# A change to a kernel

A Trainium2 kernel in raw Bass. Each change is traced through the code before it is run; then its result is given, and at the end why.

## The inputs

From the reference program:

~~~python
D_MODEL = 1024
BATCH = 1
SEQ = 512
DEPTH = 1
MEM_LEN = 256
N_MIXERS = 4
GROUP_WIDTH = D_MODEL // N_MIXERS
N_HEADS = 4
HEAD_DIM = GROUP_WIDTH // N_HEADS
GLA_KEY_DIM = HEAD_DIM // 2
GLA_LOWRANK = 16
GLA_GATE_NORM = 16.0
GDN_CONV = 4
CHUNK = 64
ROPE_BASE = 10000.0
XATTN_HEADS = 4
XATTN_HEAD_DIM = D_MODEL // XATTN_HEADS
D_FF = 2816
FFN_CONV = 3
EPS = 1e-6
IN_SPLITS = (
    GROUP_WIDTH, GROUP_WIDTH, GROUP_WIDTH, GROUP_WIDTH,
    GROUP_WIDTH, GROUP_WIDTH, GROUP_WIDTH, N_HEADS, N_HEADS, GROUP_WIDTH,
    N_HEADS * GLA_KEY_DIM, N_HEADS * GLA_KEY_DIM, GROUP_WIDTH, GLA_LOWRANK, GROUP_WIDTH,
    GROUP_WIDTH, GROUP_WIDTH, GROUP_WIDTH, GROUP_WIDTH,
)
IN_WIDTH = sum(IN_SPLITS)
DEPTH_2 = 2
RNN_WIDTH = 1024
RNN_BLOCKS = 16
RNN_CONV = 4
LRU_C = 8.0
NSA_HEADS = 16
NSA_KV_HEADS = 4
HEAD_DIM_2 = 64
GQA_REP = NSA_HEADS // NSA_KV_HEADS
CMP_BLOCK = 32
CMP_STRIDE = 16
CMP_HIDDEN = 128
SLC_BLOCK = 64
SLC_TOPK = 4
WINDOW = 256
Q_CHUNK = 64
SC_CONV = 3
def setup_inputs(seed=0):
    out = dict(first_inputs(seed))
    for name, value in second_inputs(seed + 1).items():
        if name != "x":
            out[name + "_2"] = value
    return out
def setup_inputs(seed=0):
    import zlib
    import numpy as np
    out = dict(_drawn_inputs(seed))
    spreads = {}
    factors = {'gdn_norm_w': 6.518,
     'gla_gk_bias': 8.0,
     'gla_norm_w': 6.05,
     'hgrn_norm_w': 5.979,
     'xattn_norm_w': 8.0,
     'mem_norm_w': 8.0,
     'norm_ffn_post_2': 3.081,
     'lru_b_r_2': 8.0,
     'lru_b_i_2': 7.516,
     'cmp_pe_k_2': 32.809,
     'cmp_pe_v_2': 8.0,
     'sc_conv_b_2': 6.023,
     'ffn_conv_b_2': 3.478,
     'ffn_norm_w': 8.0}
    for name, (base, spread) in spreads.items():
        noise = np.random.default_rng([zlib.crc32(name.encode()), seed]).standard_normal(out[name].shape)
        drawn = base * np.exp(spread * noise) if base else spread * noise
        out[name] = __import__('jax').numpy.asarray(drawn.astype(out[name].dtype))
    for name, factor in factors.items():
        out[name] = (out[name] * factor).astype(out[name].dtype)
    return out
~~~

## The kernel

This version passes the check below. Parts that the changes do not touch are left out, as marked.

~~~python
from contextlib import ExitStack
import numpy as np
import concourse.bass as bass
from concourse import mybir
ALU = mybir.AluOpType
ACT = mybir.ActivationFunctionType
F32 = mybir.dt.float32
F32R = mybir.dt.float32r
U32 = mybir.dt.uint32
I32 = mybir.dt.int32
AX_X = mybir.AxisListType.X
P = 128
# ... lines 13 to 31 left out
BANKS = 8
PRODUCT_BANKS = 4
# ... lines 34 to 50 left out
    at, where = 0, {}
# ... lines 52 to 55 left out
def constants():
# ... lines 57 to 59 left out
    c["ident"] = np.eye(P)
    c["ones"] = np.ones((P, P))
# ... lines 62 to 115 left out
        self.engine, self.semaphore, self.count = engine, semaphore, 0
# ... lines 117 to 124 left out
def together(k, *stages):
    with k.nc.Block() as block:
        @block.sync
        def _(sp):
# ... lines 129 to 132 left out
        def _(pe):
# ... lines 134 to 137 left out
        def _(act):
# ... lines 139 to 142 left out
        def _(pool):
# ... lines 144 to 147 left out
        def _(dve):
# ... lines 149 to 155 left out
        self.psum = ctx.enter_context(nc.psum_tensor("psum", [P, BANKS, T], F32))
# ... lines 157 to 197 left out
    def const(self, name):
        for table, where in self.tables:
            if name in where:
                a, b = where[name]
                return table[:, a:b]
# ... lines 203 to 302 left out
class Root:
    def __init__(self, k, name, width=T):
        self.k, self.width = k, width
        self.summed, self.root, self.done = (k.sem(f"{name}_{s}") for s in ("summed", "root", "rstd"))
        self.bank, self.rstd = k.psum[:, BANKS - 1, 0:width], k.rstd[:, 0:width]
    def tensor(self):
        self.k.nc.tensor.matmul(self.bank, self.k.const("ones"), self.k.sum_sq[:, 0:self.width],
# ... lines 310 to 314 left out
    def scalar(self, act):
        act.wait_ge(self.summed, 1)
        self.k.nc.scalar.activation(self.rstd, self.bank, ACT.Sqrt, bias=self.k.const("eps"), scale=1.0 / D
# ... lines 318 to 320 left out
def edge(k, name, before, first_gain, gain=None, shift=None, then=None, y=None):
    nc = k.nc
    squared, added, out = (before.signals[s] for s in ("squared", "added", "out"))
    summed, rooted, inverted, spread, renewed, resquared, counted, scaled, shifted, steps, done = (
        k.sem(f"{name}_{s}") for s in ("summed", "rooted", "inverted", "spread", "renewed", "resquared", "counted",
                                       "scaled", "shifted", "steps", "done"))
    SUMS, SPREAD = 4, 2
    ones = k.const("ones")
    def spread_root(pe, i):
        pe.wait_ge(inverted, i + 1)
        for c in range(TT):
            last = nc.tensor.matmul(k.psum[:, SPREAD + i, c * P:(c + 1) * P],
                                    k.roots[:, i, c:c + 1].broadcast_to([P, P]), k.const("ident"),
                                    start=True, stop=True)
        last.then_inc(spread, 1)
    def tensor(pe):
        pe.wait_ge(added, KT - 1)
        for c in range(TT):
            nc.tensor.matmul(k.psum[:, SUMS + c, 0:P], k.sum_sq[:, c * P:(c + 1) * P], ones, start=True, stop=False)
        pe.wait_ge(squared, KT)
        for c in range(TT):
            last = nc.tensor.matmul(k.psum[:, SUMS + c, 0:P], k.squares[:, (KT - 1) % 2, c * P:(c + 1) * P],
                                    ones, start=False, stop=True)
# ... lines 344 to 349 left out
        for j in range(KT):
            pe.wait_ge(resquared, j + 1)
            for c in range(TT):
                last = nc.tensor.matmul(k.psum[:, SUMS + c, P:2 * P], k.squares[:, j % 2, c * P:(c + 1) * P], ones,
# ... lines 354 to 411 left out
def double_edge(k, name, before, first_gain, gain, shift, then):
# ... lines 413 to 415 left out
    summed, rooted, inverted, spread, renewed, scaled, shifted, steps, done = (
        k.sem(f"{name}_{s}") for s in ("summed", "rooted", "inverted", "spread", "renewed", "scaled", "shifted",
# ... lines 418 to 420 left out
    ones = k.const("ones")
    def spread_root(pe, i):
        pe.wait_ge(inverted, i + 1)
        for c in range(TT):
            last = nc.tensor.matmul(k.psum[:, SPREAD + i, c * P:(c + 1) * P],
                                    k.roots[:, i, c:c + 1].broadcast_to([P, P]), k.const("ident"),
                                    start=True, stop=True)
        last.then_inc(spread, 1)
    def tensor(pe):
        last = (KT - 1) % 2
        pe.wait_ge(added, KT - 1)
        for c in range(TT):
            nc.tensor.matmul(k.psum[:, SUMS + c, 0:P], k.sum_sq[:, c * P:(c + 1) * P], ones, start=True, stop=False)
        pe.wait_ge(squared, KT)
        for c in range(TT):
            end = nc.tensor.matmul(k.psum[:, SUMS + c, 0:P], k.squares[:, last, c * P:(c + 1) * P], ones,
# ... lines 437 to 440 left out
        for c in range(TT):
            nc.tensor.matmul(k.psum[:, SCALED, c * P:(c + 1) * P], k.rstd[:, c * P:(c + 1) * P], ones, start=True, stop=False)
            end = nc.tensor.matmul(k.psum[:, SCALED, c * P:(c + 1) * P], k.scaled_squares[:, last, c * P:(c + 1) * P], ones,
# ... lines 444 to 497 left out
def keep_busy(k, pe, n):
    for _ in range(n):
        k.nc.tensor.matmul(k.psum[:, 1, 0:P], k.const("ident"), k.const("ones"), start=True, stop=True)
# ... lines 501 to 528 left out
def memory_projections(k, norm, before):
# ... lines 530 to 533 left out
    bank = k.psum[:, BANKS - 1, :]
# ... lines 535 to 539 left out
    def tensor(pe):
        pe.wait_ge(norm.signals["added"], KT)
        nc.tensor.matmul(bank[:, 0:MEM], k.const("ones"), k.mem_sum, start=True, stop=True).then_inc(summed, 1)
# ... lines 543 to 546 left out
        nc.tensor.matmul(bank, k.const("ones"), k.sum_sq[:], start=True, stop=True).then_inc(att_summed, 1)
        k.product(pe, "mem_v", source, MEM, v_out, banks_free=(k_out, KT))
    def scalar(act):
        act.wait_ge(summed, 1)
        nc.scalar.activation(k.mem_rstd, bank[:, 0:MEM], ACT.Sqrt, bias=k.const("eps"), scale=1.0 / D
                             ).then_inc(rooted, 1)
        act.wait_ge(att_summed, 1)
        nc.scalar.activation(k.rstd, bank, ACT.Sqrt, bias=k.const("eps"), scale=1.0 / D).then_inc(att_rooted, 1)
# ... lines 555 to 569 left out
def attention(k, memory, before):
# ... lines 571 to 581 left out
    def tensor(pe):
        def turn_values():
            pe.wait_ge(memory.signals["out"], KT)
            pe.wait_ge(memory.signals["att_inverted"], 1)
            for i, (m, g) in enumerate(groups):
                for q in range(4):
                    last = nc.tensor.transpose(k.psum[:, 4 + i, q * P:(q + 1) * P],
                                               k.mem_vt[:, 4 * g + q, m * P:(m + 1) * P], k.const("ident"))
# ... lines 590 to 604 left out
        def turn_probs(u):
# ... lines 606 to 608 left out
            for b in range(4):
                last = nc.tensor.transpose(k.psum[:, 6 + u % 2, b * P:(b + 1) * P],
                                           k.scratch[:, u % 4, b * P:(b + 1) * P], k.const("ident"))
# ... lines 612 to 735 left out
class Modulation:
    def __init__(self, k, name, first, n, per, tiles, cond, after=None):
        self.k, self.first, self.n, self.per, self.tiles, self.cond, self.after = k, first, n, per, tiles, cond, after
# ... lines 739 to 771 left out
    def finish(self, dve):
# ... lines 773 to 777 left out
        for part in range(a // KT, b // KT):
            norm = {1: "mix_pre", 2: "mix_post", 4: "ffn_pre", 5: "ffn_post"}.get(part % 6)
            if norm is not None:
                m = mod_part(k, part // 6, part % 6)
                link(nc.vector.scalar_tensor_tensor(m, m, 1.0, k.vec(f"{norm}_{part // 6}"), ALU.add, ALU.mult))
def mixer_projection(k):
# ... lines 784 to 815 left out
    with nc.Block() as block:
        @block.sync
        def _(sp):
# ... lines 819 to 831 left out
        def _(pe):
# ... lines 833 to 840 left out
            def unit_spread(i):
# ... lines 842 to 844 left out
                for c in range(TT):
                    for s in range(2):
                        col = 8 * i + 2 * c + s
                        last = nc.tensor.matmul(k.psum[head_rows(s), 5 + i % 2, c * P:(c + 1) * P],
                                                k.l2[:, col:col + 1].broadcast_to([P, HD]), k.const("ident"),
                                                start=True, stop=True)
                last.then_inc(spread, 1)
            def add_x_squares(j):
                pe.wait_ge(x_squared, j + 1)
                nc.tensor.matmul(root_bank, k.const("ones"), x_squares[j % HEADS], start=(j == 0),
# ... lines 855 to 858 left out
            def misc_turn():
# ... lines 860 to 862 left out
                for c in range(TT):
                    last = nc.tensor.transpose(k.psum[:, 7, c * P:(c + 1) * P],
                                               k.z[:, MISC, c * P:(c + 1) * P], k.const("ident"))
# ... lines 866 to 870 left out
            def key_turn(g):
                pe.wait_ge(unit, 5)
                pe.wait_ge(x_ready, 1)
                for i in range(4):
                    last = nc.tensor.transpose(
                        k.psum[:, 4 + g, i * P:(i + 1) * P],
                        k.z[:, BK + i % 2, (2 * g + i // 2) * P:(2 * g + i // 2 + 1) * P], k.const("ident"))
# ... lines 878 to 923 left out
        def _(act):
# ... lines 925 to 1027 left out
        def _(dve):
# ... lines 1029 to 1089 left out
            def accumulate(i):
                for c in range(TT):
                    at = slice(c * P, (c + 1) * P)
                    last = nc.vector.tensor_tensor_scan(k.cum[:, i, at], k.const("ones"), low[i][:, at], 0.0,
# ... lines 1094 to 1155 left out
            for j in range(n_out):
                k.split_weights(dve, name, j)
                dve.wait_ge(k.weights_used, k.product_done(name, j))
                bank = k.psum[:, j % PRODUCT_BANKS, :]
                if j in conv_tiles:
                    nc.vector.tensor_tensor(k.conv_in[:, conv_tiles.index(j), 3:3 + T], bank, k.rstd, ALU.mult
                                            ).then_inc(out, 1)
                else:
                    scale = (HD // 2) ** -0.5 if j == CQ else 1.0
                    nc.vector.scalar_tensor_tensor(k.z[:, j, :], bank, scale, k.rstd, ALU.mult, ALU.mult
# ... lines 1166 to 1201 left out
def mixers(k):
# ... lines 1203 to 1219 left out
    steps = k.sem("mx_steps")
    past = k.previous
    D0, G0 = 0, 4
    RET_BANK = (G0, D0 + 2)
# ... lines 1224 to 1261 left out
    SUM_BANK = (D0,) * 6 + (G0 + 2,) * 2
    SPREAD_BANK = (D0 + 1, D0 + 2, D0 + 3, D0 + 1, D0 + 2, D0 + 3, G0 + 3, G0)
# ... lines 1264 to 1273 left out
    def norm_spread(pe, i):
# ... lines 1275 to 1280 left out
        for c in range(TT):
            for s in range(2):
                col = 8 * i + 2 * c + s
                last = nc.tensor.matmul(k.psum[head_rows(s), SPREAD_BANK[i], c * P:(c + 1) * P],
                                        k.rstd[:, col:col + 1].broadcast_to([P, HD]), k.const("ident"),
# ... lines 1286 to 1299 left out
    def tensor(pe):
        def turn(x):
# ... lines 1302 to 1305 left out
            for i in range(4):
                t, g = (RV, BV, CV, DI)[2 * x + i // 2], i % 2
                for q in range(4):
                    last = nc.tensor.transpose(
                        k.psum[:, G0 + i, q * P:(q + 1) * P],
                        z[:, t + q % 2, (2 * g + q // 2) * P:(2 * g + q // 2 + 1) * P], k.const("ident"))
            last.then_inc(filled, 1)
        def key_pieces():
            for c in range(TT):
                for i in range(4):
                    at = slice(c * P + 32 * i, c * P + 32 * i + 32)
                    for h in range(HEADS):
                        keys, to = z[head_rows(h), BK + h // 2, at], 32 * (h // 2 * TT + c)
                        last = nc.tensor.matmul(k.psum[rows32(i), D0 + h % 2, to:to + 32], keys, keys,
                                                start=True, stop=True)
            last.then_inc(paired, 1)
        def key_halves():
# ... lines 1323 to 1331 left out
            for c in range(TT):
                for h in range(HEADS):
                    keys, to = z[head_rows(h), BK + h // 2, :], HD * (h // 2 * TT + c)
                    last = nc.tensor.matmul(k.psum[0:HD, D0 + 2 + h % 2, to:to + HD],
# ... lines 1336 to 1338 left out
        def query_products(m):
            pe.wait_ge(weighted, 2 + m)
            for c in range(TT):
                cols = slice(c * P, (c + 1) * P)
                for s in range(2):
                    rows = head_rows(s)
                    last = nc.tensor.matmul(k.psum[:, D0 + 2 + s, cols], z[rows, BK + m, cols],
# ... lines 1346 to 1377 left out
        def inverse_times(n):
            pe.wait_ge(begun, 1)
            pe.wait_ge(inverse, n)
            piecewise(k.psum[:, D0, :], k.an, k.xt).then_inc(crossed, 1)
        def inverse_update(n):
            pe.wait_ge(mixed_up, n)
            piecewise(k.psum[:, D0 + 1, :], k.xn, k.pt).then_inc(copied, 1)
        def join_first():
            pe.wait_ge(inverse, SMALL_LEVELS)
            for h in range(HEADS):
                for c in range(TT):
                    for b in range(2):
                        last = nc.tensor.matmul(k.psum[rows32(2 * b + 1), D0, piece(h, c)],
# ... lines 1391 to 1393 left out
        def join_second():
            pe.wait_ge(joints_kept, 1)
            for h in range(HEADS):
                for c in range(TT):
                    at = piece(h, c)
                    nc.tensor.matmul(k.psum[rows32(1), D0 + 1, at], k.xt[rows32(1), at], k.q32[rows32(1), at],
                                     start=True, stop=True)
                    for b in range(2):
                        rows = rows32(2 * b + 1)
                        last = nc.tensor.matmul(k.psum[rows32(2 * b), D0 + 1, at], k.q32[rows, at], k.xt[rows, at],
                                                start=True, stop=True)
            last.then_inc(joined, 1)
        def join_third():
# ... lines 1407 to 1409 left out
            for h in range(HEADS):
                for c in range(TT):
                    at = HD * ((h % 2) * TT + c)
                    last = nc.tensor.matmul(k.psum[HD:P, D0 + 2 + h // 2, at:at + HD], k.nt64[0:HD, half(h, c)],
                                            k.x11[0:HD, h * TT + c, :], start=True, stop=True)
            last.then_inc(joined, 1)
        def join_fourth():
            pe.wait_ge(joints_kept, 5)
            pe.wait_ge(quarters, 6)
            for h in range(HEADS):
                for c in range(TT):
                    at = HD * ((h % 2) * TT + c)
                    last = nc.tensor.matmul(k.psum[0:HD, D0 + h // 2, at:at + HD], k.nt64[HD:P, half(h, c)],
# ... lines 1423 to 1463 left out
            q_late, k_early = late[:, 0:2 * P], late[:, 2 * P:3 * P]
            parts = [(bwd[:, 0:P], fwd[:, P:2 * P], 0), (k_early, q_late, P),
                     (bwd[:, 2 * P:3 * P], fwd[:, 3 * P:T], 3 * P)]
            if s == CROSS_B:
                parts = [(bwd[:, P:2 * P], q_late, 0)]
            for a, b, at in parts:
                n = b.shape[1]
                for hh in range(len(heads)):
                    rows = tile_rows(hh, width)
                    last = nc.tensor.matmul(k.psum[:, room(u, s) + hh, at:at + n], a[rows, :], b[rows, :],
                                            start=True, stop=True)
            last.then_inc(filled, 1)
        def values(mixer):
            pe.wait_ge(merged, 4 if mixer == 2 else 12)
            for m in range(2):
                bank = G0 + m + (2 if mixer == 3 else 0)
                for j in range(TT):
                    for s in range(2):
                        h = 2 * m + s
                        v = k.v_tok[:, mixer, j, h * HD:(h + 1) * HD]
                        last = nc.tensor.matmul(k.psum[head_rows(s), bank, j * P:(j + 1) * P], v,
                                                k.diag[:, h, j, :], start=(j == 0), stop=(j in (0, TT - 1)))
                    if j == TT - 1:
                        continue
                    for s in range(2):
                        h = 2 * m + s
                        v = k.v_tok[:, mixer, j, h * HD:(h + 1) * HD]
                        at, n = ((0, 3 * P), (4 * P, 2 * P), (3 * P, P))[j]
                        nc.tensor.matmul(k.psum[head_rows(s), bank, (j + 1) * P:T], v,
                                         k.off[:, h, at:at + n], start=(j == 0), stop=False)
            last.then_inc(filled, 1)
        def use(x):
            u, s = uses[x]
            if x == 0:
                pe.wait_ge(ret_kept, 2)
            pe.wait_ge(taken, TURNS + x - (1 if u and 0 <= s < VALUES else 0))
            if s < BIG:
                small(u, s)
            elif s == BIG:
                big(u)
            elif s in (CROSS_A, CROSS_B):
                cross(u, s)
            else:
                values(2 if u == 0 else 3)
        def scan_keys(c):
            cols = slice(c * P, (c + 1) * P)
            pe.wait_ge(s_ready, c + 1)
            for h in range(HEADS):
                last = nc.tensor.matmul(k.psum[:, D0 + h % 2, (h // 2) * HD:(h // 2 + 1) * HD],
                                        z[head_rows(h), BK + h // 2, cols],
                                        k.state[head_rows(h), h // 2, :], start=True, stop=True)
            last.then_inc(ks, 1)
        def scan_solve(c):
            cols = slice(c * P, (c + 1) * P)
            if c == 0:
                pe.wait_ge(whole_ready, 2)
            pe.wait_ge(r_ready, c + 1)
            for h in range(HEADS):
                last = nc.tensor.matmul(k.psum[:, D0, 256 + h * HD:256 + (h + 1) * HD], k.inv_t[:, h, cols],
                                        r[:, h * HD:(h + 1) * HD], start=True, stop=True)
            last.then_inc(solved, 1)
        def scan_out(c):
            cols = slice(c * P, (c + 1) * P)
            pe.wait_ge(u_ready, c + 1)
            if c < TT - 1:
                for h in range(HEADS):
                    at = 256 + (h // 2) * HD
                    last = nc.tensor.matmul(k.psum[head_rows(h), D0 + 1, at:at + HD],
                                            k.k_tok[:, c, h * HD:(h + 1) * HD], u_[:, h * HD:(h + 1) * HD],
                                            start=True, stop=True)
                last.then_inc(grown, 1)
            for m in range(2):
                if c >= 1:
                    for s in range(2):
                        rows = head_rows(s)
                        nc.tensor.matmul(k.psum[rows, D0 + 2 + m, cols], k.state[rows, m, :],
                                         k.qg[rows, m, cols], start=True, stop=False)
                for s in range(2):
                    h = 2 * m + s
                    last = nc.tensor.matmul(k.psum[head_rows(s), D0 + 2 + m, cols],
# ... lines 1544 to 1549 stand in the diff
        inverse_times(1)
        query_products(0)
        inverse_update(1)
        turn(1)
        query_products(1)
        inverse_times(2)
        ret_scores(0)
        ret_scores(1)
        inverse_update(2)
        ret_values(0)
        ret_scores(2)
        inverse_times(3)
        ret_values(1)
        ret_scores(3)
        inverse_update(3)
        ret_values(2)
        ret_scores(4)
        ret_values(3)
        ret_scores(5)
        inverse_times(4)
        ret_values(4)
        ret_scores(6)
        inverse_update(4)
        ret_values(5)
        ret_scores(7)
        ret_values(6)
# ... lines 1576 to 1601 stand in the diff
        scan_solve(3)
        use(12)
        scan_out(3)
        use(13)
        use(14)
        for i in range(4):
            norm_sums(pe, i)
        use(15)
        use(16)
        for i in range(3):
            norm_spread(pe, i)
        use(17)
        use(18)
        norm_spread(pe, 3)
        use(19)
        use(20)
        for i in (4, 5):
            norm_sums(pe, i)
        use(21)
        use(22)
        for i in (4, 5):
            norm_spread(pe, i)
        for x in range(23, len(uses)):
            use(x)
        pe.wait_ge(valued, 4)
        for _ in range(8):
            nc.tensor.matmul(k.psum[:, D0 + 1, 3 * P:T], k.const("ident"), k.const("ones"), start=True, stop=True)
        for i in (6, 7):
            norm_sums(pe, i)
        for _ in range(4):
            nc.tensor.matmul(k.psum[:, D0 + 1, 3 * P:T], k.const("ident"), k.const("ones"), start=True, stop=True)
    def scalar(act):
        def turned_keep(x):
            act.wait_ge(filled, x + 1)
            for i in range(2):
                step = nc.scalar.copy(k.v_tok[:, 2 * x + i, :, :],
                                      k.psum[:, G0 + 2 * i:G0 + 2 * i + 2, :])
            step.then_inc(taken, 1)
        def ret_keep(m):
            act.wait_ge(ret_mixed, TT * (m + 1))
            nc.scalar.copy(k.o[:, m, :], k.psum[:, G0 + 2 + m, :]).then_inc(ret_kept, 1)
        def keep_first():
            act.wait_ge(joined, 1)
            nc.scalar.copy(k.q32, k.psum[:, D0, :]).then_inc(joints_kept, 1)
        def keep_second():
            act.wait_ge(joined, 2)
            act.wait_ge(cleared, 4)
            nc.scalar.activation(k.x11[HD // 2:HD, :, 0:32], quarter(k.psum[HD // 2:HD, D0 + 1, :]), ACT.Copy,
                                 scale=-1.0).then_inc(joints_kept, 1)
            for b in (1, 0):
                rows, to = rows32(2 * b), slice(HD * b + 32, HD * b + HD)
                nc.scalar.activation(inv_pieces[rows, :, to], quarter(k.psum[rows, D0 + 1, :]), ACT.Copy,
                                     scale=-1.0).then_inc(joints_kept, 1)
        def keep_third():
            act.wait_ge(joined, 3)
            nc.scalar.copy(k.nt64[HD:P, :], k.psum[HD:P, D0 + 2:D0 + 4, :]).then_inc(joints_kept, 1)
        def keep_fourth():
            act.wait_ge(joined, 4)
            for b in range(2):
                nc.scalar.activation(inv_pieces[0:HD, 2 * TT * b:2 * TT * (b + 1), HD:P],
                                     k.psum[0:HD, D0 + b, :].rearrange("p (n x) -> p n x", x=HD), ACT.Copy,
                                     scale=-1.0).then_inc(whole_ready, 1)
        def decay(t):
            act.wait_ge(diffed, 2 * (t + 1))
            nc.scalar.activation(e[t % AHEAD], e[t % AHEAD], ACT.Exp).then_inc(decayed, 1)
        def cross_factors(u):
            act.wait_ge(ends, u + 1)
            nc.scalar.activation(fwd, units[u][0], ACT.Exp).then_inc(factors, 1)
            nc.scalar.activation(bwd, bwd, ACT.Exp).then_inc(factors, 1)
        def big_keep(u):
            heads = units[u][4]
            a, b = heads[0], heads[-1] + 1
            banks = slice(room(u, BIG), room(u, BIG) + b - a)
            if u:
                act.wait_ge(filled, use_at(0, VALUES) + 1)
            else:
                act.wait_ge(cleared, 1)
            act.wait_ge(filled, use_at(u, BIG) + 1)
            for i in range(2):
                rows = slice(HD * i, HD * i + 32)
# ... lines 1682 to 1698 left out
        def cross_keep(u, s):
# ... lines 1700 to 1703 left out
            for a in range(heads[0], heads[-1] + 1, 2):
                bank = room(u, s) + a - heads[0]
                step = nc.scalar.copy(k.off[:, a:a + 2, at:at + n], k.psum[:, bank:bank + 2, 0:n])
            step.then_inc(taken, 1)
        def values_keep(u):
            act.wait_ge(filled, use_at(u, VALUES) + 1)
            mixer = 2 if u == 0 else 3
            bank = G0 if u == 0 else G0 + 2
            nc.scalar.copy(k.o[:, 2 * mixer:2 * mixer + 2, :], k.psum[:, bank:bank + 2, :]).then_inc(taken, 1)
# ... lines 1713 to 1765 left out
        for m in range(2):
            nc.scalar.copy(k.o[:, 2 + m, :], k.psum[:, D0 + 2 + m, :]).then_inc(delta_kept, 1)
# ... lines 1768 to 1826 left out
    def vector(dve):
        link = Link(dve, steps)
        def pairs_of(bank, at, n):
            return k.psum[:, bank:bank + 2, at:at + 2 * n].rearrange("p s (m x) -> p m s x", m=2)
        def fours(a, n):
            return a.rearrange("p (m s x) -> p m s x", m=2, s=2)
        def first_inverse():
            dve.wait_ge(paired, 1)
            link(nc.vector.tensor_tensor(fours(k.ntc, P), pairs_of(D0, 0, P), fours(k.ratio_c, P), ALU.mult))
# ... lines 1836 to 1842 left out
        def halves():
# ... lines 1844 to 1853 left out
            nc.vector.tensor_tensor(
                k.nt64[0:HD, :].rearrange("p (m s c x) -> p m s c x", m=2, s=2, c=TT),
                k.psum[0:HD, D0 + 2:D0 + 4, :].rearrange("p s (m c x) -> p m s c x", m=2, c=TT),
                k.ratio[0:HD, :, :].rearrange("p (m s) (c x) -> p m s c x", m=2, x=P)[:, :, :, :, HD:P],
                ALU.mult).then_inc(weighted, 1)
        def weight(m):
# ... lines 1860 to 1863 left out
            nc.vector.tensor_tensor(r2, k.psum[:, D0 + 2:D0 + 4, :], r2, ALU.mult).then_inc(weighted, 1)
        def cross_part_of(n):
            dve.wait_ge(crossed, n)
            nc.vector.tensor_tensor(quarter(k.pt), quarter(k.psum[:, D0, :]),
                                    k.const("small_masks")[:, 32 * n:32 * n + 32].unsqueeze(1)
                                    .broadcast_to([P, 16, 32]), ALU.mult).then_inc(mixed_up, 1)
        def update(n):
            dve.wait_ge(copied, n)
            link(nc.vector.tensor_tensor(k.xt, k.xt, k.psum[:, D0 + 1, :], ALU.subtract))
# ... lines 1873 to 1895 left out
        def take(u, s):
# ... lines 1897 to 1906 left out
            bank = room(u, s)
            nc.vector.copy_predicated(
                k.comp[:, a * P:b * P].rearrange("p (h c x) -> p h c x", c=TT, x=32),
                mask.unsqueeze(1).unsqueeze(1).bitcast(U32).broadcast_to([P, b - a, TT, 32]),
                k.psum[:, bank:bank + b - a, 0:P].rearrange("p h (c x) -> p h c x", x=32)).then_inc(taken, 1)
# ... lines 1912 to 1941 left out
        def scan_rest(c):
# ... lines 1943 to 1949 left out
            link(nc.vector.tensor_tensor(
                r.rearrange("p (g o d) -> p o g d", g=2, o=2),
                k.psum[:, D0:D0 + 2, 0:2 * HD].rearrange("p o (g d) -> p o g d", g=2),
# ... lines 1953 to 1955 left out
        def scan_solved(c):
# ... lines 1957 to 1959 left out
            nc.vector.tensor_copy(u_, k.psum[:, D0, 256:512]).then_inc(u_ready, 1)
        def scan_state(c):
            dve.wait_ge(grown, c + 1)
            dve.wait_ge(done_out, c + 1)
            for m in range(2):
                step = nc.vector.scalar_tensor_tensor(
                    k.state[:, m, :], k.state[:, m, :], k.whole[:, m, c:c + 1],
                    k.psum[:, D0 + 1, 256 + m * HD:256 + (m + 1) * HD], ALU.mult, ALU.add)
# ... lines 1968 to 2078 left out
def residual_product(k, name, rhs, gain=None, mod=None, before=None, next_gain=None,
                     mixed=None, attended=None, memory=None):
    nc = k.nc
    out, squared, added, steps, done = (k.sem(f"{name}_{s}") for s in ("out", "squared", "added", "steps",
                                                                       "done"))
    high = k.sem(f"{name}_high")
    squared_scaled, added_scaled = (k.sem(f"{name}_{s}_scaled") for s in ("squared", "added"))
# ... lines 2086 to 2153 left out
def ffn_up(k, idx, before=None):
    nc = k.nc
    name = f"up_{idx}"
    both = idx == 0
    out, padded, tapped, gate_done, risen, hid_done, steps = (
        k.sem(f"{name}_{s}") for s in ("out", "padded", "tapped", "gate", "risen", "hid", "steps"))
# ... lines 2160 to 2247 left out
def plain_product(k, name, rhs, y, mod=None, before=None):
    nc = k.nc
    out, squared, added = (k.sem(f"{name}_{s}") for s in ("out", "squared", "added"))
# ... lines 2251 to 2286 left out
def ab_front(k, before):
# ... lines 2288 to 2358 left out
    def tensor(pe):
        def gate_turn():
            pe.wait_ge(out, GL + 1)
            for c in range(TT):
                last = nc.tensor.transpose(k.psum[:, 4, c * P:(c + 1) * P], k.z[:, GL, c * P:(c + 1) * P],
                                           k.const("ident"))
            last.then_inc(gate_turned, 1)
        def hidden(kind):
# ... lines 2367 to 2375 left out
            nc.tensor.matmul(k.psum[:, (6, 4)[kind], 0:1], pe_sums[:, kind, :], k.const("ones")[:, 0:1],
# ... lines 2377 to 2401 left out
        def probs_turn(i):
            pe.wait_ge(gated, i + 1)
            for g in range(NG):
                last = nc.tensor.transpose(k.psum[:, 4 + i, g * P:(g + 1) * P],
                                           k.scratch[:, i, g * P:(g + 1) * P], k.const("ident"))
# ... lines 2407 to 2445 left out
        def values(t):
# ... lines 2447 to 2450 left out
            for a in range(2):
                x_high, x_low = (k.rounded(part) for part in k.normed(2 * t + a))
                for c in range(TT):
                    if t == 0 and a == 0:
                        pe.wait_ge(out, n_tiles - TT + c + 1)
                    at, bank = slice(c * P, (c + 1) * P), k.psum[:, (n_tiles + c) % PRODUCT_BANKS, :]
                    nc.tensor.matmul(bank, x_high[:, at], w_high[:, a, :], start=(t == 0 and a == 0), stop=False)
                    nc.tensor.matmul(bank, x_high[:, at], w_low[:, a, :], start=False, stop=False)
                    last = nc.tensor.matmul(bank, x_low[:, at], w_high[:, a, :], start=False,
# ... lines 2460 to 2467 left out
    def scalar(act):
        link = Link(act, asteps)
        def evacuate(j):
# ... lines 2471 to 2473 left out
            bank, tile = k.psum[:, j % PRODUCT_BANKS, :], order[j]
            if XR <= tile < GR:
# ... lines 2476 to 2478 left out
                nc.scalar.activation(k.z[:, tile, :], bank, ACT.Identity, bias=k.vec("ab_conv_b")[:, i:i + 1],
                                     scale=k.vec("ab_conv")[:, 3 * KT + i:3 * KT + i + 1])
                nc.scalar.copy(raw[i % 2], bank).then_inc(out, 1)
            elif j == GL:
                nc.scalar.activation(k.z[:, j, :], bank, ACT.Sigmoid).then_inc(out, 1)
            else:
                nc.scalar.copy(k.z[:, tile, :], bank).then_inc(out, 1)
# ... lines 2486 to 2667 left out
            link(nc.vector.tensor_tensor(t3, t3, k.const("earlier").unsqueeze(1).broadcast_to([P, NG, 64]),
                                         ALU.mult))
# ... lines 2670 to 2769 left out
def sparse_attention(k, recurrent):
# ... lines 2771 to 2786 left out
    with nc.Block() as block:
        @block.gpsimd
        def _(pool):
# ... lines 2790 to 2811 left out
        def _(pe):
# ... lines 2813 to 2824 left out
            def transposes(m):
# ... lines 2826 to 2828 left out
                for s in range(2):
                    pe.wait_ge(normed, 2 * m + s + 1)
                    for j in range(keys(i, b)[1]):
                        last = nc.tensor.transpose(k.psum[:, 4 + s, j * P:(j + 1) * P],
                                                   k.rows[:, row(m, s), j * P:(j + 1) * P], k.const("ident"))
                last.then_inc(turned, 1)
            def values(m):
                p, i, b = items[m]
                first, nk = keys(i, b)
                bank = k.psum[:, 6 + p % 2, :]
                if i == 0 and b == 0:
# ... lines 2840 to 2842 left out
                    for s in range(2):
                        g = group(p, s)
                        nc.tensor.matmul(bank[group_rows(s), :], k.cmp_v[rows, g, :], k.cmp_pt[rows, g, :],
# ... lines 2846 to 2848 left out
                for j in range(nk):
                    for s in range(2):
                        g = group(p, s)
                        last = nc.tensor.matmul(bank[group_rows(s), i * P:(i + 1) * P],
# ... lines 2853 to 2866 left out
        def _(dve):
# ... lines 2868 to 2911 left out
        def _(act):
# ... lines 2913 to 2994 left out
def build(nc, dram, wheres, vec_at):
    with ExitStack() as ctx:
# ... lines 2997 to 3014 left out
        with ExitStack() as first:
            k.tables.append((k.sb("consts_1", [P, dram["consts_1"].shape[1]], ctx=first), wheres[1]))
            k.ratio_c = k.sb("ratio_c", [P, T], ctx=first)[:]
            with ExitStack() as a:
                k.z = k.sb("z1", [P, 31, T], ctx=a)
                upper = k.sb("upper", [P, 12, T], ctx=a)
                with ExitStack() as b:
# ... lines 3022 to 3052 left out
                    k.mix_gain = [1.0, 1.0] + [k.vec(s) for s in ("gdn_norm", "gla_norm", "hgrn_norm")
                                               for _ in range(2)]
# ... lines 3055 to 3088 left out
        at = dram["consts_2"].shape[1]
# ... lines 3090 to 3150 left out
def laid_out(x, mem, positions, mix_norm_w, w_in, gdn_conv_w, gdn_a_log, gdn_dt_bias, gdn_norm_w,
# ... lines 3152 to 3160 left out
    for i, (table, _) in enumerate(tables):
        a[f"consts_{i}"] = table
    wheres = [where for _, where in tables]
# ... lines 3164 to 3232 left out
    at, vec_at = 0, {}
# ... lines 3234 to 3253 left out
~~~

## The check

Each version is built for the chip and then run in the instruction-level simulator with its race detector on. The run must end, and the outputs must be finite and agree with the reference within bounds. A version can fail by a data race, a semaphore race, a deadlock, NaN or inf, wrong values, a read of memory that it has not written, or a refusal by the build. The simulator fills memory that was never written with NaN and refuses most reads of bytes that still belong to an earlier tile.

## Change 1, to the kernel above

~~~diff
--- before.py
+++ after.py
@@ -1544,6 +1544,9 @@
                                             u_[:, h * HD:(h + 1) * HD], k.ratio[:, h, cols],
                                             start=(c == 0), stop=True)
             last.then_inc(done_out, 1)
+        def busy(bank, at, n):
+            for _ in range(n):
+                nc.tensor.matmul(k.psum[:, bank, at:at + P], k.const("ident"), k.const("ones"), start=True, stop=True)
         key_pieces()
         key_halves()
         turn(0)
@@ -1576,26 +1579,39 @@
         join_first()
         ret_values(7)
         join_second()
+        busy(D0, 0, 6)
         use(0)
         join_third()
+        busy(D0, 0, 3)
         use(1)
+        busy(D0, 0, 2)
         join_fourth()
+        busy(D0 + 2, 0, 3)
         use(2)
+        busy(D0 + 2, 0, 4)
         use(3)
+        busy(D0 + 2, 0, 4)
         scan_solve(0)
         use(4)
+        busy(D0 + 1, 3 * P, 3)
         scan_out(0)
         use(5)
+        busy(D0 + 1, 3 * P, 3)
         scan_keys(1)
         use(6)
+        busy(D0 + 1, 3 * P, 3)
         scan_solve(1)
         use(7)
+        busy(D0 + 1, 3 * P, 3)
         scan_out(1)
         use(8)
+        busy(D0 + 1, 3 * P, 3)
         scan_keys(2)
+        busy(D0 + 1, 3 * P, 2)
         scan_solve(2)
         use(9)
         scan_out(2)
+        busy(D0 + 1, 3 * P, 2)
         use(10)
         scan_keys(3)
         use(11)
~~~

### Trace

1. Hunks in diff order.
- New helper `busy(bank, at, n)`: n matmuls of `ident` by `ones` into `k.psum[:, bank, at:at + P]`, all 128 partitions, `start=True, stop=True`, with no wait and no increment.
- After `join_second`: bank D0 = 0, columns 0:128, six times. After `join_third` (3) and after `use(1)` (2): the same place.
- After `join_fourth` (3), `use(2)` (4) and `use(3)` (4): bank 2, columns 0:128.
- After `use(4)` through `use(8)`: bank 1, columns 384:512, three each. Directly after `scan_keys(2)` and directly after `scan_out(2)`: the same place, two each.

2. Legality. The operands `ident` and `ones` are the pair that `keep_busy` and the closing fillers already use. The output is [128,128] fp32, 512 bytes, inside one 2 KiB bank. 384 + 128 = 512, so the last column is in bounds. No semaphore count changes, so no wait target shifts. The matmuls never block, so they add no edge to a wait cycle.

3. Bank 0 fillers after `join_second`. Does anyone still read bank 0? `join_first` wrote it, and `keep_first` copies it with `nc.scalar.copy(k.q32, k.psum[:, D0, :]).then_inc(joints_kept, 1)`. `join_second` begins with `pe.wait_ge(joints_kept, 1)`, so that read has completed. The DVE reads in `cross_part_of` precede the `mixed_up` increments consumed by `inverse_update`. The following groups at bank 0 are `join_fourth`'s single start/stop matmuls on rows 0:64. `keep_fourth` waits for `joined` 4, after which no filler touches bank 0. These fillers close.

4. Bank 2 fillers after `join_fourth`. `keep_third` reads `k.psum[HD:P, D0 + 2:D0 + 4, :]`. The ACT increments of `joints_kept` are 1 from `keep_first`, 3 from `keep_second` and 1 from `keep_third`, so 5. `join_fourth` waits for 5, which closes that reader. The waits of `join_third` and the definition of `room` are left out, so possible `use` rooms in bank 2 cannot be checked directly.

5. Accumulation bits in bank 2. Does a filler set bits that corrupt `scan_out`? For c = 0 the final matmul has `start=(c == 0)`, hence True, on both row halves, which clears bits across bank × quadrants. For c = 1, the state product has `start=False` at columns 128:256 and relies on clear bits there. All bank 2 fillers come before `scan_out(0)`; once scanning begins, fillers are in bank 1. PE matmuls complete in program order by the Trainium skill's TensorE page, so the c = 0 clear follows every bank 2 filler. Closed.

6. Bits in bank 1. `scan_keys` writes columns 0:128 with `start=True, stop=True`; `scan_out` writes 256:384 likewise. No group stays open in bank 1, so clearing its bits loses no sum. Values are safe.

7. Bank 1 filler after `use(4)`. `join_fourth` left h = 2, 3 results in bank 1 rows 0:64, columns 0:512. `keep_fourth` with b = 1 reads them and increments `whole_ready` for the second time. `scan_solve(0)` waits for `whole_ready` 2 before this filler, so the read is complete. The filler precedes `scan_out(0)`, whose `grown` increment releases the next DVE read. Closed.

8. Bank 1 filler after `use(5)`. `scan_out(0)` writes columns 256:384 and does `last.then_inc(grown, 1)`, then ends with `done_out`. DVE `scan_state(0)` waits for both at 1 and reads `k.psum[:, D0 + 1, 256 + m * HD:256 + (m + 1) * HD]`, m = 0, 1, so columns 256:320 and 320:384. The PE waits in `use(5)` on `taken`, then writes columns 384:512 of bank 1. Whether that `taken` value implies the DVE read has finished depends on DVE order that is left out, so this place alone does not decide.

9. Fillers directly behind scan steps. The order is `scan_keys(2)`, `busy(D0 + 1, 3 * P, 2)`, `scan_solve(2)`. `scan_keys(2)` waits for `s_ready` 3, writes bank 0 and bank 1 columns 0:128, and its last matmul increments `ks`. The reader is DVE `scan_rest`, on `k.psum[:, D0:D0 + 2, 0:2 * HD]`, bank 1 included. Its wait line is left out, but it consumes those products and so follows them.

The PE meets no wait between the `ks` increment and the two fillers. The next PE wait is `pe.wait_ge(r_ready, c + 1)` in `scan_solve(2)`, after the fillers. The filler has no increment, and the DVE wait for the products does not cover it. The DVE read of bank 1 columns 0:128 and the PE write of bank 1 columns 384:512 are therefore unordered on every schedule.

10. Do disjoint columns save it? The byte ranges 0:512 and 1536:2048 of the bank do not overlap. The Trainium skill's PSUM page states that a TensorE write and a VectorE read in one bank × quadrant at once collide, even at disjoint columns, and asks for semaphore guards by bank. Both accesses span all four quadrants. The check counts a PSUM bank conflict as a data race.

11. Same question at `scan_out(2)`. It increments `grown` to 3 and `done_out` to 3, which `scan_state(2)` on bank 1 columns 256:384 waits for, while `busy(D0 + 1, 3 * P, 2)` follows at once with no wait. Whether the two are ordered depends on DVE order that is left out. The filler after `scan_keys(1)` and `use(6)` has a `taken` wait between, whose relation to `scan_rest` is left out.

12. Contrast with the visible original. `scan_solve` waits for `r_ready` before touching bank 0 after the DVE read; `scan_keys(c + 1)` waits for `s_ready` before returning to bank 1; the closing fillers follow `valued` 4. The fillers of step 9 lack such a guard.

13. Weighing. Values, bits, counts, bounds and legality close. The bank 0 fillers close, and the bank 2 fillers close apart from the unseen `room`. The unguarded bank 1 pairings remain: possible first after `use(5)`, certain by missing order after `scan_keys(2)`. The forecast is a PSUM bank conflict reported as a data race. The remaining doubt is that the bytes are disjoint, which a purely byte-wise detector would accept.

Verdict before the run: it fails with a data race (chance of passing: 35 in 100).

### Result

The version failed with a data race.

~~~text
PsumBankConflict: PSUM bank conflict (core 0): DVE READ(psum) and the earlier PE WRITE(psum) both use PSUM bank 1, partitions 0-31, and nothing orders them: the earlier instruction is PE instruction #2074 and engine DVE is only synchronized with PE instructions through #2071.
Prior Instruction I-3068 :  PE Matmult out=[dt.float32@psum_set+896:[[4096, 128], [1, 128]]] in=[dt.float32@consts_0_set+128:[[385, 128], [1, 128]], dt.float32@consts_0_set:[[385, 128], [1, 128]]] start_tensor_calc=True stop_tensor_calc=True tile_size=(128, 128) tile_position=(0, 0) 
Current Instruction I-5808 : DVE TensorScalarPtr wait:S[ds_out]>=1 out=[dt.float32@state_set:[[128, 128], [1, 64]]] in=[dt.float32@state_set:[[128, 128], [1, 64]], dt.float32@whole_set:[[8, 128], [1, 1]], dt.float32@psum_set+768:[[4096, 128], [1, 64]]] op0=AluOpType.mult reverse0=False op1=AluOpType.add reverse1=False apply_transpose=False is_tensor_scalar_addr=False is_scalar_tensor_tensor=True is_tensor_tensor_scan=False negate_second_output=False  update:S[mx_steps]++1
~~~

## Trying a fix

The DVE instruction is `scan_state(0)`, m = 0: it waits for `ds_out` 1 and reads `psum_set+768`, bank 1, column 256. PE write #2074 at `psum_set+896` is a `busy(D0 + 1, 3 * P, 3)` matmul, column 384. `scan_out(0)` releases the read; DVE is synchronized only through #2071, and the filler line after `use(5)` follows. The `taken` wait that step 8 left open gives no order. The fillers after `use(8)` repeat this against `scan_state`, those after `use(6)` and `scan_keys(2)` against `scan_rest`. The repair needs a bank without readers then. Bank 2 is PE's alone until the last `done_out`; bank 0 would still meet `scan_rest`. Fillers there set written-bits, so the state product must start its own group.

~~~diff
--- before.py
+++ after.py
@@ -1597,8 +1597,8 @@
         scan_out(0)
         use(5)
-        busy(D0 + 1, 3 * P, 3)
+        busy(D0 + 2, 3 * P, 3)
         scan_keys(1)
         use(6)
-        busy(D0 + 1, 3 * P, 3)
+        busy(D0 + 2, 3 * P, 3)
         scan_solve(1)
         use(7)
~~~

Placeholder wording is avoided: no DVE or ACT read of bank 2 is printed between `scan_out(0)` and the final copy, so the moved fillers meet no reader, and `start=True` clears the bits on its own rows. Chance of passing: 50 in 100.

The patched version failed with a data race.

~~~text
PsumBankConflict: PSUM bank conflict (core 0): DVE READ(psum) and the earlier PE WRITE(psum) both use PSUM bank 1, partitions 0-31, and nothing orders them: the earlier instruction is PE instruction #2167 and engine DVE is only synchronized with PE instructions through #2160. Two engines may not access one 2048-byte PSUM bank within the same 32-partition quadrant at the same time, reads included and whether or not their bytes overlap (here partitions 0-127 on PE and 0-127 on DVE): the bank is one single-ported RAM per partition and the hardware does not arbitrate. On trn2 the NEFF runs to completion and NRT reports TRAINIUM_NC_ERROR_TYPE_PSUM_COLLISION (NRT_EXEC_COMPLETED_WITH_ERR, code 1004), a colliding read can return corrupted data and a colliding Activation or DVE write is mostly dropped; measured for every pairing of a PE write, an Activation read or write and a DVE read or write in one block, clean across quadrants and across banks. Order the two with a semaphore wait, or put them on different banks. (neuron-cc's scheduler fences such pairs, in a pass concourse does not run; T
~~~

### A second try, on top of the first

The first fault no longer shows, but the patch fell short of its own cause: it moved only the fillers after `use(5)` and `use(6)`, and its edit of the state product changed nothing, since that line already had `start=True`. The new message, cut before its instructions, names bank 1 again: PE write #2167, with DVE synchronized only through #2160. Five filler lines still stand there, two of them behind a released read: after `use(8)` against `scan_state(1)` and after `scan_keys(2)` against `scan_rest(2)`; a third is after `scan_out(2)`. #2167 is likely a filler after `use(8)` or `scan_keys(2)`. All three need the bank that only PE uses during the scan, bank 2; bank 0 would meet `scan_rest`. Columns 384:512 stay free until `scan_out(3)`, whose state product starts its group afresh.

~~~diff
--- before.py
+++ after.py
@@ -1606,11 +1606,11 @@
         scan_out(1)
         use(8)
-        busy(D0 + 1, 3 * P, 3)
+        busy(D0 + 2, 3 * P, 3)
         scan_keys(2)
-        busy(D0 + 1, 3 * P, 2)
+        busy(D0 + 2, 3 * P, 2)
         scan_solve(2)
         use(9)
         scan_out(2)
-        busy(D0 + 1, 3 * P, 2)
+        busy(D0 + 2, 3 * P, 2)
         use(10)
         scan_keys(3)
~~~

The remaining bank 1 fillers, after `use(4)` and `use(7)`, follow `r_ready` waits and precede the `grown` increment that releases the next read. The moved ones meet no printed reader, and the run got past those after `use(5)`. `scan_out(3)` clears the bits on its rows and overwrites columns 384:512, while earlier columns keep their data. An unseen reader of bank 2 or a conflict behind this one remains possible, but passing is likely. Chance of passing: 86 in 100.

The patched version passed the check.

The pass confirms that moving the five filler lines to bank 2 removes the conflicts; the patched version was not run on a chip. It cures the fault without a wait and gives up none of the fillers. That no other engine uses bank 2 then rested on left-out lines, `room` among them; the pass supports it. The second message is cut before its instructions, so which filler line it names is not shown. "All three need the bank that only PE uses" is false: after `use(8)` and `scan_out(2)`, no printed DVE read of bank 0 is released before the next `scan_keys`. The second try also speaks of an edit of the state product, but the first patch as printed has none; the line stands in the kernel with `start=True`.

## Why change 1 failed

The rule that decides is that of the Trainium skill's PSUM page: two engines must be ordered per bank × quadrant, and disjoint columns do not help. Before the change, `scan_keys` returned to bank 1 behind `s_ready`, and `scan_out` behind `u_ready`. A filler waits for nothing itself, and the wait on `taken` in `use` gave no such order.

On a chip, an overlap in time raises `PSUM_COLLISION` and may corrupt the read, so harm is possible there. Not run.

The trace in hindsight. Steps 8 to 10 decided it. Step 8 named the first reported pair, the filler after `use(5)` against `scan_state(0)`, but left it open, and the result settles it as unordered; step 10 supplied the bank rule, and ends the doubt of step 13 about a byte-wise detector.

Step 5 is wrong where it gives the state product `start=False` and lets it rely on clear bits: the printed line has `start=True`, so it clears the bits of its bank and quadrants itself. This is what lets a filler set written-bits in columns 384:512 of bank 2 before `scan_out(3)`.

Step 9 inferred the left-out wait of `scan_rest`, and step 4 left `room` open. The second run shows that mending two filler lines was not enough. In the patched version the fillers of steps 9 and 11 keep their places but go to bank 2; neither was tested alone.

To carry over. When dummy matmuls are inserted to keep the PE busy, check for each one that semaphores order it, before or after, against every read or write by another engine in the same PSUM bank and quadrants, whatever columns the dummy writes.
